# A change to a kernel

A Trainium2 kernel in Tile. Each change is traced through the code before it is run; then its result is given, and at the end why.

## The inputs

From the reference program:

~~~python
D_MODEL = 2048
BATCH = 1
SEQ = 256
DEPTH = 2
N_MIXERS = 3
PLE_DIM = 256
FFN_DIM = ((8 * D_MODEL + 3 * 256 - 1) // (3 * 256)) * 256
RMS_EPS = 1e-6
ROPE_THETA = 500000.0
NEG_INF = -1e30
FORCED_SCORE = 1e9
SSD_INNER = 2 * D_MODEL
SSD_HEAD_DIM = 64
SSD_HEADS = SSD_INNER // SSD_HEAD_DIM
SSD_GROUPS = 8
SSD_STATE = 128
SSD_CONV = 4
SSD_CHUNK = 128
SSD_CONV_DIM = SSD_INNER + 2 * SSD_GROUPS * SSD_STATE
SSD_PROJ = SSD_INNER + SSD_CONV_DIM + SSD_HEADS
LRU_WIDTH = D_MODEL
LRU_BLOCK_DIM = 256
LRU_BLOCKS = LRU_WIDTH // LRU_BLOCK_DIM
LRU_CONV = 4
LRU_C = 8.0
NSA_HEAD_DIM = 128
NSA_HEADS = D_MODEL // NSA_HEAD_DIM
NSA_KV_GROUPS = 4
NSA_HPG = NSA_HEADS // NSA_KV_GROUPS
NSA_QDIM = NSA_HEADS * NSA_HEAD_DIM
NSA_KVDIM = NSA_KV_GROUPS * NSA_HEAD_DIM
NSA_PROJ = NSA_QDIM + 6 * NSA_KVDIM + 3 * NSA_HEADS
ROT_DIM = NSA_HEAD_DIM // 4
CMP_LEN = 32
CMP_STRIDE = 16
SEL_LEN = 64
SEL_TOPK = 16
WINDOW = 512
Q_BLOCK = 128
N_NSA = DEPTH // N_MIXERS
~~~

The reference program's inputs, by name, type and shape:

~~~text
x: float32 [1, 256, 2048]
p: float32 [2, 1, 256, 256]
positions: int32 [1, 256]
norm_mix: float32 [2, 2048]
norm_ffn: float32 [2, 2048]
norm_ple: float32 [2, 2048]
w_ple_up: float32 [2, 256, 2048]
w_ple_gate: float32 [2, 2048, 2048]
w_ffn_in: float32 [2, 2048, 11264]
w_ffn_out: float32 [2, 5632, 2048]
norm_final: float32 [2048]
ssd_in_proj: float32 [1, 2048, 10304]
ssd_conv_w: float32 [1, 4, 6144]
ssd_conv_b: float32 [1, 6144]
ssd_dt_bias: float32 [1, 64]
ssd_a_log: float32 [1, 64]
ssd_d: float32 [1, 64]
ssd_norm: float32 [1, 4096]
ssd_out_proj: float32 [1, 4096, 2048]
lru_in_proj: float32 [1, 2048, 4096]
lru_conv_w: float32 [1, 4, 2048]
lru_conv_b: float32 [1, 2048]
lru_wa: float32 [1, 8, 256, 256]
lru_ba: float32 [1, 2048]
lru_wx: float32 [1, 8, 256, 256]
lru_bx: float32 [1, 2048]
lru_a_param: float32 [1, 2048]
lru_out_proj: float32 [1, 2048, 2048]
nsa_in_proj: float32 [0, 2048, 5168]
nsa_cmp_pe: float32 [0, 2, 32, 128]
nsa_cmp_w1: float32 [0, 2, 4096, 128]
nsa_cmp_w2: float32 [0, 2, 128, 128]
nsa_out_proj: float32 [0, 2048, 2048]
~~~

## The kernel

This version passes the check below.

~~~python
from collections import deque
from contextlib import ExitStack
import numpy as np
import concourse.bass as bass
import concourse.tile as tile
from concourse import mybir
from concourse._compat import with_exitstack
from concourse.masks import make_identity
F32 = mybir.dt.float32
F32R = mybir.dt.float32r
I32 = mybir.dt.int32
AF = mybir.ActivationFunctionType
ALU = mybir.AluOpType
P = 128
T = 256
D = 2048
KT = D // P
FFN = 5632
EPS = 1e-6
PW = 512
NB = PW // P
KG = 2
RUN = 16
_VEC = {}
_n = 0
for _name, _w in (
    ("norm_mix", 32), ("norm_ffn", 32), ("norm_ple", 32), ("norm_final", 16),
    ("ssd_cw", 4 * 48), ("ssd_cb", 48), ("ssd_norm", 32), ("ssd_d", 32),
    ("lru_cw", 64), ("lru_cb", 16), ("lru_ba", 16), ("lru_bx", 16), ("lru_ap", 16),
    ("dt_bias", 1), ("a_log", 1),
):
    _VEC[_name] = _n
    _n += _w
NVEC = _n
class Trunk:
    def __init__(self, ctx, tc):
        self.tc, self.nc = tc, tc.nc
        nc = self.nc
        pool = lambda name, bufs, **kw: ctx.enter_context(tc.tile_pool(name=name, bufs=bufs, **kw))
        self.const = pool("const", 1)
        self.act = pool("act", 48)
        self.wraw = pool("wraw", 5)
        self.wsp = pool("wsp", 4)
        self.tmp = pool("tmp", 2)
        self.ssd = pool("ssd", 2)
        self.ps = pool("ps", 8, space=bass.MemoryType.PSUM)
        self.side = deque()
        self.credit = 0.0
        self.last_table = None
        self.post = deque()
        c = self.const
        self.ident = c.tile([P, P], F32, name="ident")
        make_identity(nc, self.ident)
        self.identr = c.tile([P, P], F32R, name="identr")
        nc.vector.tensor_copy(self.identr, self.ident)
        self.sel = c.tile([P, 64], F32R, name="sel")
        nc.vector.tensor_tensor(self.sel, self.ident[:, :64], self.ident[:, 64:], ALU.add)
        self.ones = c.tile([P, P], F32, name="ones")
        nc.vector.memset(self.ones, 1.0)
        warm = c.tile([P, 1], F32, name="warm")
        nc.scalar.activation(warm, self.ones[:, :1], AF.Identity)
        mask = self.act.tile([P, 256], F32, name="mask", tag="a")
        nc.gpsimd.memset(mask, 0.0)
        for o in (0, P):
            nc.gpsimd.affine_select(
                out=mask[:, o:o + P], in_=mask[:, o:o + P],
                compare_op=ALU.is_ge, fill=-1e30, base=0, pattern=[[1, P]], channel_multiplier=-1)
        self.mask = c.tile([P, 256], F32R, name="maskr")
        nc.vector.tensor_copy(self.mask, mask)
        self.vecs = c.tile([P, NVEC], F32, name="vecs")
        self.h = c.tile([P, KT, T], F32, name="h")
    def vec(self, name, i=0):
        o = _VEC[name] + i
        return self.vecs[:, o:o + 1]
    def table(self, out, in_, func, **kw):
        i = self.nc.scalar.activation(out, in_, func, **kw).ins
        if self.last_table is not None:
            self.tc.add_manual_dep(
                i, self.last_table.name,
                mybir.DependencyInfo(mybir.DependencyClass.NoSync, mybir.DependencyReason.DATA),
                reason="table order")
        self.last_table = i
    def bank(self):
        return self.ps.tile([P, 512], F32, name="bank", tag="bank")
    @staticmethod
    def advance(queue):
        while queue:
            try:
                next(queue[0])
                return
            except StopIteration:
                queue.popleft()
    def pump(self, n):
        self.credit = min(self.credit + n, n + 1)
        while self.credit >= 1:
            self.credit -= 1
            self.advance(self.side)
    def drain_post(self):
        while self.post:
            self.advance(self.post)
    def drain_side(self):
        while self.side:
            self.advance(self.side)
    def split(self, src):
        nc = self.nc
        x = self.act.tile([P, 2 * T], F32R, name="x", tag="a")
        nc.scalar.copy(x[:, :T], src)
        nc.vector.tensor_tensor(x[:, T:], src, x[:, :T].bitcast(F32), ALU.subtract)
        return x
    def split_scaled(self, src, w):
        nc = self.nc
        x = self.act.tile([P, 2 * T], F32R, name="x", tag="a")
        nc.scalar.activation(x[:, :T], src, AF.Copy, scale=w)
        nc.vector.scalar_tensor_tensor(x[:, T:], src, w, x[:, :T].bitcast(F32), ALU.mult, ALU.subtract)
        return x
    def total(self, b, t=None):
        nc = self.nc
        s = self.tmp.tile([P, T], F32, name="s", tag="s", bufs=3)
        nc.scalar.copy(s, b[:, T:])
        if t is None:
            t = self.tmp.tile([P, T], F32, name="t", tag="t", bufs=7)
        nc.vector.tensor_tensor(t, b[:, :T], s, ALU.add)
        return t
    def totals(self, banks):
        return [self.total(b) for b in banks]
    def scaled(self, t, r):
        self.nc.vector.tensor_tensor(t, t, r, ALU.mult)
        return t
    def square_add(self, acc, src, first):
        nc = self.nc
        if first:
            nc.scalar.activation(acc, src, AF.Square)
        else:
            q = self.tmp.tile([P, T], F32, name="q", tag="q")
            nc.scalar.activation(q, src, AF.Square)
            nc.vector.tensor_tensor(acc, acc, q, ALU.add)
    def rstd(self, acc, n, out, wait=4, last=False):
        nc = self.nc
        yield
        yield
        b = self.bank()
        for c in range(2):
            for i, a in enumerate(acc):
                nc.tensor.matmul(b[:, c:c + 1], a[:, c * P:(c + 1) * P], self.ones[:, 0:1],
                                 start=c + i == 0, stop=i == len(acc) - 1, skip_group_check=True)
        st = lambda name, dt=F32: self.tmp.tile([P, 2], dt, name=name, tag=name)
        v, t, hv = st("rs_v"), st("rs_t"), st("rs_h")
        nc.vector.tensor_scalar(v, b[:, 0:2], 1.0 / n, EPS, ALU.mult, ALU.add)
        nc.vector.tensor_scalar(hv, v, -0.5, None, ALU.mult)
        y = st("rs_y", I32)
        cur = y.bitcast(F32)
        if last:
            self.table(t, v, AF.Sqrt)
            nc.vector.reciprocal(cur, t)
        else:
            g = st("rs_g", I32)
            nc.vector.tensor_scalar(g, v.bitcast(I32), 1, None, ALU.logical_shift_right)
            nc.vector.tensor_scalar(y, g, -1, 0x5F3759DF, ALU.mult, ALU.add)
        for i in range(1 if last else 3):
            nc.vector.tensor_tensor(t, cur, cur, ALU.mult)
            nc.vector.tensor_tensor(t, t, hv, ALU.mult)
            nxt = st(f"rs_y{i % 2}")
            nc.vector.scalar_tensor_tensor(nxt, t, 1.5, cur, ALU.add, ALU.mult)
            cur = nxt
        dg = self.tmp.tile([P, 2, P], F32, name="dg", tag="dg", bufs=1)
        for c in range(2):
            nc.vector.tensor_scalar(dg[:, c, :], self.ident, cur[:, c:c + 1], None, ALU.mult)
        for _ in range(wait):
            yield
        b2 = self.bank()
        for c in range(2):
            nc.tensor.matmul(b2[:, c * P:(c + 1) * P], self.ones, dg[:, c, :],
                             start=c == 0, stop=True, skip_group_check=True)
        if last:
            out.append(b2[:, :T])
        else:
            r = self.tmp.tile([P, T], F32, name="r", tag="r", bufs=3)
            nc.scalar.copy(r, b2[:, :T])
            out.append(r)
    def weights(self, w, width=PW, kt=KG, also=None):
        nc = self.nc
        raw = self.wraw.tile([P, kt, width], F32, name="raw", tag="raw")
        nc.sync.dma_start(raw, w)
        if also:
            also()
        n = max(1, 1024 // width)
        for k in range(0, kt, n):
            hi = self.wsp.tile([P, n, width], F32R, name="hi", tag="hi")
            lo = self.wsp.tile([P, n, width], F32R, name="lo", tag="lo")
            src = raw[:, k:k + n, :]
            nc.scalar.copy(hi, src)
            nc.vector.tensor_tensor(lo, src, hi.bitcast(F32), ALU.subtract)
            yield [(hi[:, i, :], lo[:, i, :]) for i in range(n)]
    def panel(self, w, xs, pump=1.4, kt=KG, nb=NB, pre=None, post=True, apart=False):
        nc = self.nc
        banks = [self.bank() for _ in range(nb)]
        nk = w.shape[0] * kt
        todo = []
        size = RUN // nb
        count = [0, 0]
        def product(j, k, part, lo):
            b, x, wt = banks[j], xs[k], part[lo][:, j * P:(j + 1) * P]
            if lo:
                nc.tensor.matmul(b[:, T:], wt, x[:, :T], start=False, stop=k == nk - 1, skip_group_check=True)
            else:
                nc.tensor.matmul(b, wt, x, start=k == 0, stop=False, skip_group_check=True)
            count[0] += 1 if lo else 2
            while count[0] >= 3 * nb * (count[1] + 1):
                count[1] += 1
                if post:
                    self.advance(self.post)
                self.pump(pump)
        def group(last):
            if last and apart:
                for j in range(nb):
                    for lo in (0, 1):
                        for k, part in todo:
                            product(j, k, part, lo)
            else:
                for k, part in todo:
                    for j in range(nb):
                        product(j, k, part, 0)
                order = [(j, k, part) for k, part in todo for j in range(nb)]
                if last:
                    order.sort(key=lambda o: o[0])
                for j, k, part in order:
                    product(j, k, part, 1)
            todo.clear()
        k = 0
        for g in range(w.shape[0]):
            for parts in self.weights(w[g], nb * P, kt, pre and (lambda: pre(g))):
                for part in parts:
                    todo.append((k, part))
                    k += 1
                    if len(todo) == size or k == nk:
                        group(k == nk)
        if post:
            self.drain_post()
        return banks
    def norm_block(self, i, norm, layer, square=True):
        hb = self.h[:, i, :]
        if i == 0:
            self.u = []
        if norm != "norm_final":
            self.u.append(self.split_scaled(hb, self.vec(norm, layer * KT + i)))
        if square:
            self.norm_square(i, norm == "norm_final" and i == KT - 1)
        if norm == "norm_final":
            self.nc.scalar.activation(hb, hb, AF.Copy, scale=self.vec(norm, i))
    def norm_square(self, i, apart=False):
        if i == 0 or apart:
            self.acc = [] if i == 0 else self.acc
            self.acc.append(self.tmp.tile([P, T], F32, name="acc", tag="acc"))
        self.square_add(self.acc[-1], self.h[:, i, :], i == 0 or apart)
    def norm_end(self, last=False):
        out, acc = [], self.acc
        yield from self.rstd(acc, D, out, last=last)
        self.r = out[0]
    def add_to_h(self, i, t):
        hb = self.h[:, i, :]
        self.nc.vector.tensor_tensor(hb, hb, t, ALU.add)
    def out_product(self, w, xs, norm, layer, pump=1.25, between=None, panels=range(D // PW)):
        for n in panels:
            if between:
                between(n)
            for j, t in enumerate(self.totals(self.panel(w[n], xs, pump))):
                self.add_to_h(n * NB + j, t)
                if norm:
                    self.norm_block(n * NB + j, norm, layer)
    def conv(self, t, cw, cb, ntap, i, out):
        nc = self.nc
        nc.scalar.activation(out, t, AF.Identity, bias=self.vec(cb, i), scale=self.vec(cw, 3 * ntap + i))
        for d in (1, 2, 3):
            nc.vector.scalar_tensor_tensor(out[:, d:], t[:, :T - d], self.vec(cw, (3 - d) * ntap + i),
                                           out[:, d:], ALU.mult, ALU.add)
    def softplus(self, v, n):
        nc = self.nc
        e, s, q, p = (self.act.tile([P, n], F32, name=f"sp{k}", tag="a") for k in range(4))
        nc.vector.tensor_scalar(s, v, -1.0, None, ALU.mult)
        nc.vector.tensor_tensor(s, s, v, ALU.min)
        self.table(e, s, AF.Exp)
        nc.vector.tensor_scalar(s, e, 2.0, None, ALU.add)
        nc.vector.reciprocal(s, s)
        nc.vector.tensor_tensor(s, s, e, ALU.mult)
        nc.vector.tensor_tensor(q, s, s, ALU.mult)
        nc.vector.tensor_scalar(p, q, 2.0 / 17.0, None, ALU.mult)
        for k in (15, 13, 11, 9, 7, 5, 3):
            nc.vector.scalar_tensor_tensor(p, p, 2.0 / k, q, ALU.add, ALU.mult)
        nc.vector.scalar_tensor_tensor(p, p, 2.0, s, ALU.add, ALU.mult)
        nc.vector.tensor_scalar(s, v, 0.0, None, ALU.max)
        nc.vector.tensor_tensor(p, p, s, ALU.add)
        return p
    def ssd_mixer(self, w_dt, w_in, w_out, load):
        nc = self.nc
        u = self.u = []
        pool = self.ssd
        bc = [self.act.tile([P, 2, T], F32, name=f"bc{i}", tag="a") for i in range(8)]
        y, done = {}, []
        def conv_silu(j, t, out):
            c = self.tmp.tile([P, T], F32, name="c", tag="c", bufs=3)
            self.conv(t, "ssd_cw", "ssd_cb", 48, j, c)
            self.table(out, c, AF.Silu)
        def bc_part(n, ts, first=False):
            if first:
                for i in range(0, KT, 4):
                    for k in range(i, i + 4):
                        self.norm_square(k)
                    yield
                yield from self.norm_end()
            for j, t in enumerate(ts):
                i = n * NB + j
                conv_silu(32 + i, self.scaled(t, self.r), bc[i // 2][:, i % 2, :])
                yield
                yield
        def dt_part(t):
            t = self.scaled(t, self.r)
            v = self.act.tile([P, T], F32, name="dt_v", tag="a")
            nc.vector.tensor_scalar(v, t, self.vec("dt_bias"), None, ALU.add)
            dt = self.softplus(v, T)
            yield
            a = pool.tile([P, 1], F32, name="a_neg", tag="a_neg", bufs=1)
            self.table(a, self.vec("a_log"), AF.Exp)
            nc.vector.tensor_scalar(a, a, -1.0, None, ALU.mult)
            adt = self.act.tile([P, T], F32, name="adt", tag="a")
            nc.vector.tensor_scalar(adt, dt, a, None, ALU.mult)
            cs = self.act.tile([P, 384], F32, name="cs", tag="a")
            for c in range(2):
                nc.vector.tensor_tensor_scan(cs[:, c * P:(c + 1) * P], self.ones, adt[:, c * P:(c + 1) * P],
                                             0.0, ALU.mult, ALU.add)
            nc.vector.tensor_scalar(cs[:, 256:], cs[:, P:256], cs[:, P - 1:P], None, ALU.add)
            csr = pool.tile([P, 384], F32R, name="csr", tag="csr", bufs=1)
            nc.scalar.copy(csr, cs)
            nc.vector.tensor_tensor(csr[64:, :], cs[64:, :], csr[64:, :].bitcast(F32), ALU.subtract)
            yield
            yield
            b = self.bank()
            for i, src in enumerate((dt[:, :P], dt[:, P:], cs[:, :P], cs[:, P:256])):
                nc.tensor.transpose(b[:, i * P:(i + 1) * P], src, self.ident)
            dts = pool.tile([P, 2, P], F32, name="dts", tag="dts", bufs=1)
            ncs = pool.tile([P, 2, P], F32, name="ncs", tag="ncs", bufs=1)
            nc.vector.tensor_copy(dts, b[:, :256])
            nc.vector.tensor_scalar(ncs, b[:, 256:], -1.0, None, ALU.mult)
            self.csr, self.dts, self.ncs = csr, dts, ncs
            yield
        def of0(t):
            return t[:, :384].rearrange("p (a b) -> p a b", a=3)[:, 0:3:2, :]
        def group(g, ts):
            xs = [self.act.tile([P, 2, T], F32, name=f"xs{i}", tag="a") for i in range(2)]
            xs = [t[:, i, :] for t in xs for i in range(2)]
            for j, t in enumerate(ts):
                conv_silu(g * NB + j, self.scaled(t, self.r), xs[j])
                yield
            b = self.bank()
            bt, ct = bc[g // 2][:, g % 2, :], bc[4 + g // 2][:, g % 2, :]
            nc.tensor.matmul(of0(b), bt[:, :P], ct, start=True, stop=True, skip_group_check=True)
            nc.tensor.matmul(b[:, P:256], bt[:, P:], ct[:, P:], start=False, stop=True, skip_group_check=True)
            cm = pool.tile([P, 384], F32, name="cm", tag="cm")
            nc.scalar.copy(cm, b[:, :384])
            xdt = []
            yield
            for c in range(2):
                yield
                b = self.bank()
                for j in range(NB):
                    nc.tensor.transpose(b[:, j * P:(j + 1) * P], xs[j][:, c * P:(c + 1) * P], self.ident)
                x = self.act.tile([P, PW], F32, name="xdt", tag="a")
                nc.vector.tensor_tensor(
                    x.rearrange("p (h c) -> p h c", h=8), b.rearrange("p (h c) -> p h c", h=8),
                    self.dts[:, c, g * 8:g * 8 + 8].unsqueeze(2).to_broadcast([P, 8, 64]), ALU.mult)
                xdt.append(x)
            yield
            es = []
            for j in range(NB + 1):
                cur, es = es, []
                if j < NB:
                    for hh in range(2):
                        hd = g * 8 + j * 2 + hh
                        rb = self.bank()
                        nc.tensor.matmul(rb[:, :256], self.identr, self.mask, start=True, stop=False,
                                         skip_group_check=True)
                        nc.tensor.matmul(rb[:, :384], self.sel[:, hd:hd + 1].to_broadcast([P, P]), self.csr,
                                         start=False, stop=True, skip_group_check=True)
                        e = pool.tile([P, 384], F32, name="e", tag="e", bufs=3)
                        self.table(of0(e), of0(rb), AF.Exp, bias=self.ncs[:, 0, hd:hd + 1])
                        self.table(e[:, P:256], rb[:, P:256], AF.Exp, bias=self.ncs[:, 1, hd:hd + 1])
                        nc.vector.tensor_tensor(e, e, cm, ALU.mult)
                        es.append(e)
                        yield
                if j > 0:
                    i = j - 1
                    yb = self.bank()
                    for hh, e in enumerate(cur):
                        ch = slice(i * P + hh * 64, i * P + hh * 64 + 64)
                        o = yb[hh * 64:hh * 64 + 64, :]
                        nc.tensor.matmul(o[:, :256], xdt[0][:, ch], of0(e), start=True, stop=False,
                                         skip_group_check=True)
                        nc.tensor.matmul(o[:, P:256], xdt[1][:, ch], e[:, P:256], start=False, stop=True,
                                         skip_group_check=True)
                    if i % 2 == 0:
                        y[g, i // 2] = self.act.tile([P, 2, T], F32, name="y", tag="a")
                    nc.vector.scalar_tensor_tensor(y[g, i // 2][:, i % 2, :], xs[i],
                                                   self.vec("ssd_d", g * NB + i), yb[:, :256],
                                                   ALU.mult, ALU.add)
                    if i == NB - 1:
                        done.append(g)
                    yield
        def gated(g, ts):
            while len(done) <= g:
                self.advance(self.side)
            acc = self.tmp.tile([P, T], F32, name="gacc", tag="gacc", bufs=1)
            for j, t in enumerate(ts):
                self.scaled(t, self.r)
                z = self.tmp.tile([P, T], F32, name="c", tag="c", bufs=3)
                self.table(z, t, AF.Silu)
                yj = y[g, j // 2][:, j % 2, :]
                nc.vector.tensor_tensor(yj, yj, z, ALU.mult)
                self.square_add(acc, yj, j == 0)
                yield
            out = []
            yield from self.rstd([acc], 512, out)
            for j in range(NB):
                t = self.tmp.tile([P, T], F32, name="c", tag="c", bufs=3)
                nc.vector.scalar_tensor_tensor(t, y[g, j // 2][:, j % 2, :], self.vec("ssd_norm", g * NB + j),
                                               out[0], ALU.mult, ALU.mult)
                yn.append(self.split(t))
                yield
        ts = self.totals(self.panel(w_in[18], u, pre=load))
        self.post.append(bc_part(2, ts, True))
        ts = self.totals(self.panel(w_in[19], u))
        self.post.append(bc_part(3, ts))
        ts = self.totals(self.panel(w_dt, u, kt=8, nb=1, post=False))
        self.side.append(dt_part(ts[0]))
        for n in (0, 1):
            ts = self.totals(self.panel(w_in[16 + n], u, pump=0.3))
            self.post.append(bc_part(n, ts))
        for g in range(8):
            ts = self.totals(self.panel(w_in[8 + g], u, pump=1.35))
            self.side.append(group(g, ts))
        yn = []
        for g in range(8):
            banks = self.panel(w_in[g], u)
            self.post.append(gated(g, self.totals(banks)))
        self.out_product(w_out, yn, "norm_ffn", 0)
    def lru_mixer(self, w_in, w_gates, w_out):
        nc, u = self.nc, self.u
        sp = self.softplus_neg_a()
        xc, xop = [], []
        def convs(n, ts):
            if n == 0:
                yield from self.norm_end()
            for j, t in enumerate(ts):
                self.scaled(t, self.r)
                i = n * NB + j
                if i % 2 == 0:
                    xc.append(self.act.tile([P, 2, T], F32, name="xc", tag="a"))
                c = xc[-1][:, i % 2, :]
                self.conv(t, "lru_cw", "lru_cb", 16, i, c)
                yield
                xop.append(self.split(c))
                yield
            self.side.append(gates(n))
        hs = []
        def gates(q):
            quad = lambda name: [t[:, i, :] for t in [
                self.act.tile([P, 2, T], F32, name=f"{name}{k}", tag="a") for k in range(2)] for i in range(2)]
            rt, it = quad("rt"), quad("it")
            for m, (bias, dst) in enumerate((("lru_ba", rt), ("lru_bx", it))):
                ws = [t for ts in self.weights(w_gates[q, m], T, 4) for t in ts]
                for blk in range(2):
                    for j in range(2):
                        b = self.bank()
                        for k in range(2):
                            hi, lo = ws[blk * 2 + k]
                            x = xop[q * 4 + blk * 2 + k]
                            nc.tensor.matmul(b, hi[:, j * P:(j + 1) * P], x,
                                             start=k == 0, stop=False, skip_group_check=True)
                            nc.tensor.matmul(b[:, T:], lo[:, j * P:(j + 1) * P], x[:, :T],
                                             start=False, stop=k == 1, skip_group_check=True)
                        t = self.total(b)
                        self.table(dst[blk * 2 + j], t, AF.Sigmoid,
                                             bias=self.vec(bias, q * 4 + blk * 2 + j))
                        yield
            th, at = quad("th"), quad("at")
            for j in range(4):
                i = q * 4 + j
                self.table(th[j], rt[j], AF.Tanh, scale=sp[1][:, i:i + 1])
            yield
            for j in range(4):
                i = q * 4 + j
                self.table(at[j], rt[j], AF.Exp, scale=sp[0][:, i:i + 1])
            yield
            for j in range(4):
                i = q * 4 + j
                a = at[j]
                e2 = self.tmp.tile([P, T], F32, name="c", tag="c", bufs=3)
                nc.vector.tensor_tensor(e2, a, a, ALU.mult)
                nc.vector.scalar_tensor_tensor(th[j], e2, 1.0, th[j], ALU.add, ALU.mult)
                nc.vector.tensor_tensor(it[j], it[j], xc[i // 2][:, i % 2, :], ALU.mult)
                yield
            for j in range(4):
                self.table(th[j], th[j], AF.Sqrt, scale=2.0 ** 60)
            yield
            for j in range(4):
                bt = th[j]
                nc.vector.scalar_tensor_tensor(bt, bt, 2.0 ** -30, it[j], ALU.mult, ALU.mult)
                if j % 2 == 0:
                    hs.append(self.act.tile([P, 2, T], F32, name="hs", tag="a"))
                nc.vector.tensor_tensor_scan(hs[-1][:, j % 2, :], at[j], bt, 0.0, ALU.mult, ALU.add)
                yield
        ys = [], []
        def gated(n, gt):
            for t in gt:
                self.table(t, self.scaled(t, self.r), AF.Gelu_apprx_tanh)
            yield
            for j, t in enumerate(gt):
                i = n * NB + j
                nc.vector.tensor_tensor(t, t, hs[i // 2][:, i % 2, :], ALU.mult)
                ys[n // 2].append(self.split(t))
                yield
        for kind, n in (("x", 0), ("x", 1), ("g", 0), ("x", 2), ("g", 1), ("x", 3), ("o", 0), ("o", 1),
                        ("g", 2), ("g", 3), ("o", 2), ("o", 3), ("o", 4), ("o", 5), ("o", 6), ("o", 7)):
            if kind == "x":
                self.post.append(convs(n, self.totals(self.panel(w_in[4 + n], u, pump=1.15))))
            elif kind == "g":
                gt = [self.act.tile([P, 2, T], F32, name=f"gt{i}", tag="a") for i in range(2)]
                gt = [t[:, i, :] for t in gt for i in range(2)]
                for b, t in zip(self.panel(w_in[n], u, pump=1.15), gt):
                    self.total(b, t)
                self.side.append(gated(n, gt))
            else:
                m = n // 4
                while len(ys[m]) < 8:
                    self.advance(self.side)
                self.out_product(w_out[:, 4 * m:4 * m + 4], ys[m], "norm_ffn" if m else None, 1,
                                 pump=0.8, panels=(n % 4,))
    def softplus_neg_a(self):
        nc, pool = self.nc, self.const
        v = pool.tile([P, KT], F32, name="ap_v")
        o = _VEC["lru_ap"]
        nc.vector.tensor_scalar(v, self.vecs[:, o:o + KT], -1.0, None, ALU.mult)
        p = self.softplus(v, KT)
        neg = pool.tile([P, KT], F32, name="ap_neg")
        pos = pool.tile([P, KT], F32, name="ap_pos")
        nc.vector.tensor_scalar(neg, p, -8.0, None, ALU.mult)
        nc.vector.tensor_scalar(pos, p, 8.0, None, ALU.mult)
        return neg, pos
    def ffn(self, layer, w_in, w_out, between):
        nc, u = self.nc, self.u
        def gate(ts, gs, first):
            if first:
                yield from self.norm_end()
            for t in ts:
                s = self.tmp.tile([P, T], F32, name="sg", tag="sg", bufs=4)
                self.table(s, self.scaled(t, self.r), AF.Silu)
                nc.vector.tensor_tensor(s, s, self.r, ALU.mult)
                gs.append(s)
                yield
        def hidden(ts, gs, hid):
            for t, s in zip(ts, gs):
                nc.vector.tensor_tensor(t, t, s, ALU.mult)
                hid.append(self.split(t))
                yield
        for g0, g1 in ((0, 6), (6, 11)):
            hid = []
            for n in range(g0, g1):
                gs = []
                self.post.append(gate(self.totals(self.panel(w_in[2 * n], u)), gs, n == 0))
                self.post.append(hidden(self.totals(self.panel(w_in[2 * n + 1], u)), gs, hid))
            last = g1 == 11
            self.out_product(w_out[:, 2 * g0:2 * g1], hid, "norm_ple" if last else None, layer,
                             between=between if last else None)
    def ple_up(self, n, w_up, pt, up):
        for j, b in enumerate(self.panel(w_up[n], pt, kt=2)):
            if j % 2 == 0:
                up.append(self.act.tile([P, 2, T], F32, name="up", tag="a"))
            self.total(b, up[-1][:, j % 2, :])
    def ple(self, w_gate, up, norm, nlayer):
        nc, u = self.nc, self.u
        def gate(n, ts):
            if n == 0:
                yield from self.norm_end()
            for j, t in enumerate(ts):
                i = n * NB + j
                self.table(t, self.scaled(t, self.r), AF.Sigmoid)
                nc.vector.tensor_tensor(t, t, up[i // 2][:, i % 2, :], ALU.mult)
                self.add_to_h(i, t)
                self.norm_block(i, norm, nlayer)
                yield
                yield
                yield
        for n in range(D // PW):
            last = norm == "norm_final" and n == D // PW - 1
            ts = self.totals(self.panel(w_gate[n], u, apart=last))
            self.post.append(gate(n, ts))
        self.drain_post()
@with_exitstack
def trunk(ctx, tc, xT, pT, vecs, w_dt, w_ssd_in, w_ssd_out, w_lru_in, w_lru_gates, w_lru_out,
          w_ffn_in, w_ffn_out, w_ple_up, w_ple_gate, out):
    nc = tc.nc
    k = Trunk(ctx, tc)
    def load(g):
        if g == 0:
            nc.sync.dma_start(k.vecs[:, :32], vecs[:, :32])
        nc.sync.dma_start(k.h[:, g * 2:g * 2 + 2, :], xT[:, g * 2:g * 2 + 2, :])
        if g == 7:
            nc.sync.dma_start(k.vecs[:, 32:], vecs[:, 32:])
        for i in range(g * 2, g * 2 + 2):
            k.u.append(k.split_scaled(k.h[:, i, :], k.vec("norm_mix", i)))
    for layer in range(2):
        if layer == 0:
            k.ssd_mixer(w_dt, w_ssd_in, w_ssd_out, load)
        else:
            k.lru_mixer(w_lru_in, w_lru_gates, w_lru_out)
        up, ops = [], []
        def between(n):
            if n == 0:
                pt = k.act.tile([P, 2, T], F32, name="pt", tag="a")
                nc.sync.dma_start(pt, pT[:, layer])
                ops.extend(k.split(pt[:, i, :]) for i in range(2))
            elif n == 1:
                k.ple_up(0, w_ple_up[layer], ops, up)
                k.ple_up(1, w_ple_up[layer], ops, up)
            elif n == 2:
                k.ple_up(2, w_ple_up[layer], ops, up)
                k.ple_up(3, w_ple_up[layer], ops, up)
        k.ffn(layer, w_ffn_in[layer], w_ffn_out[layer], between)
        k.ple(w_ple_gate[layer], up, "norm_final" if layer else "norm_mix", 1 - layer)
    for _ in k.norm_end(True):
        pass
    i = 0
    for n in (1, 2, 3, 4, 4, 2):
        o = k.h[:, i:i + n, :]
        nc.vector.tensor_tensor(o, o, k.r.unsqueeze(1).to_broadcast([P, n, T]), ALU.mult)
        nc.sync.dma_start(out[:, i:i + n, :], o)
        i += n
def _tiles(w, kg=KG, pw=PW):
    k, n = w.shape
    return np.ascontiguousarray(w.reshape(k // (P * kg), kg, P, n // pw, pw).transpose(3, 0, 2, 1, 4))
def _cols(v):
    return v.reshape(-1, P).T
def _layout(a):
    f = {}
    x = a["x"][0]
    f["xT"] = x.reshape(T, KT, P).transpose(2, 1, 0)
    f["pT"] = a["p"][:, 0].reshape(2, T, 2, P).transpose(3, 0, 2, 1)
    heads = lambda v: np.concatenate([v, v]).reshape(P, 1)
    vec = {
        "norm_mix": _cols(a["norm_mix"]), "norm_ffn": _cols(a["norm_ffn"]), "norm_ple": _cols(a["norm_ple"]),
        "norm_final": _cols(a["norm_final"]), "ssd_cw": _cols(a["ssd_conv_w"][0]),
        "ssd_cb": _cols(a["ssd_conv_b"][0]), "ssd_norm": _cols(a["ssd_norm"][0]),
        "ssd_d": _cols(np.repeat(a["ssd_d"][0], 64)), "lru_cw": _cols(a["lru_conv_w"][0]),
        "lru_cb": _cols(a["lru_conv_b"][0]), "lru_ba": _cols(a["lru_ba"][0]), "lru_bx": _cols(a["lru_bx"][0]),
        "lru_ap": _cols(a["lru_a_param"][0]), "dt_bias": heads(a["ssd_dt_bias"][0]),
        "a_log": heads(a["ssd_a_log"][0]),
    }
    f["vecs"] = np.concatenate([vec[n] for n in _VEC], axis=1)
    w = a["ssd_in_proj"][0]
    dt = w[:, 10240:]
    f["w_dt"] = np.concatenate([dt, dt], axis=1).reshape(2, 8, P, P).transpose(0, 2, 1, 3)
    f["w_ssd_in"] = _tiles(w[:, :10240])
    f["w_ssd_out"] = _tiles(a["ssd_out_proj"][0])
    f["w_lru_in"] = _tiles(a["lru_in_proj"][0])
    g = np.stack([a["lru_wa"][0], a["lru_wx"][0]])
    f["w_lru_gates"] = g.reshape(2, 4, 4, P, T).transpose(1, 0, 3, 2, 4)
    f["w_lru_out"] = _tiles(a["lru_out_proj"][0])
    fi = a["w_ffn_in"].reshape(2, D, 2, 11, PW).transpose(0, 1, 3, 2, 4).reshape(2, D, 2 * FFN)
    f["w_ffn_in"] = np.stack([_tiles(fi[i]) for i in range(2)])
    f["w_ffn_out"] = np.stack([_tiles(a["w_ffn_out"][i]) for i in range(2)])
    f["w_ple_up"] = np.stack([_tiles(a["w_ple_up"][i], 2) for i in range(2)])
    f["w_ple_gate"] = np.stack([_tiles(a["w_ple_gate"][i]) for i in range(2)])
    return {n: np.ascontiguousarray(v) for n, v in f.items()}
def kernel(**inputs):
    import concourse.bacc as bacc
    from concourse.bass_utils import run_bass_kernel_spmd
    nc = bacc.Bacc("TRN2", target_bir_lowering=False, num_devices=1)
    arrays, args = {}, {}
    for name, v in _layout({n: np.asarray(v) for n, v in inputs.items()}).items():
        arrays[f"in_{name}_dram"] = v
        args[name] = nc.dram_tensor(f"in_{name}_dram", v.shape, mybir.dt.from_np(v.dtype),
                                    kind="ExternalInput").ap()
    out = nc.dram_tensor("out_0_dram", (P, KT, T), F32, kind="ExternalOutput").ap()
    with tile.TileContext(nc) as tc:
        trunk(tc, out=out, **args)
    r = run_bass_kernel_spmd(nc, [arrays], core_ids=[0])
    y = r.results[0]["out_0_dram"]
    return np.ascontiguousarray(y.transpose(2, 1, 0).reshape(1, T, D))
~~~

## The check

Each version is built for the chip and then run in the instruction-level simulator with its race detector on. The run must end, and the outputs must be finite and agree with the reference within bounds. A version can fail by a data race, a semaphore race, a deadlock, NaN or inf, wrong values, a read of memory that it has not written, or a refusal by the build. The simulator fills memory that was never written with NaN and refuses most reads of bytes that still belong to an earlier tile. Tile gives a tile its slot at its first write; tiles of one tag take their slots in the order in which the code first writes them, while other ready work may be reordered; a deadlock over slots is found when the kernel is built.

## Change 1, to the kernel above

~~~diff
--- before.py
+++ after.py
@@ -51,22 +51,17 @@
         c = self.const
         self.ident = c.tile([P, P], F32, name="ident")
         make_identity(nc, self.ident)
-        self.identr = c.tile([P, P], F32R, name="identr")
-        nc.vector.tensor_copy(self.identr, self.ident)
         self.sel = c.tile([P, 64], F32R, name="sel")
         nc.vector.tensor_tensor(self.sel, self.ident[:, :64], self.ident[:, 64:], ALU.add)
         self.ones = c.tile([P, P], F32, name="ones")
         nc.vector.memset(self.ones, 1.0)
         warm = c.tile([P, 1], F32, name="warm")
         nc.scalar.activation(warm, self.ones[:, :1], AF.Identity)
-        mask = self.act.tile([P, 256], F32, name="mask", tag="a")
-        nc.gpsimd.memset(mask, 0.0)
-        for o in (0, P):
-            nc.gpsimd.affine_select(
-                out=mask[:, o:o + P], in_=mask[:, o:o + P],
-                compare_op=ALU.is_ge, fill=-1e30, base=0, pattern=[[1, P]], channel_multiplier=-1)
-        self.mask = c.tile([P, 256], F32R, name="maskr")
-        nc.vector.tensor_copy(self.mask, mask)
+        self.mask = c.tile([P, P], F32, name="mask")
+        nc.gpsimd.memset(self.mask, 1.0)
+        nc.gpsimd.affine_select(
+            out=self.mask, in_=self.mask,
+            compare_op=ALU.is_ge, fill=0.0, base=0, pattern=[[1, P]], channel_multiplier=-1)
         self.vecs = c.tile([P, NVEC], F32, name="vecs")
         self.h = c.tile([P, KT, T], F32, name="h")
     def vec(self, name, i=0):
@@ -355,7 +350,10 @@
             nc.tensor.matmul(of0(b), bt[:, :P], ct, start=True, stop=True, skip_group_check=True)
             nc.tensor.matmul(b[:, P:256], bt[:, P:], ct[:, P:], start=False, stop=True, skip_group_check=True)
             cm = pool.tile([P, 384], F32, name="cm", tag="cm")
-            nc.scalar.copy(cm, b[:, :384])
+            nc.vector.tensor_tensor(
+                cm[:, :256].rearrange("p (a b) -> p a b", a=2), b[:, :256].rearrange("p (a b) -> p a b", a=2),
+                self.mask.unsqueeze(1).to_broadcast([P, 2, P]), ALU.mult)
+            nc.scalar.copy(cm[:, 256:], b[:, 256:384])
             xdt = []
             yield
             for c in range(2):
@@ -369,41 +367,43 @@
                     self.dts[:, c, g * 8:g * 8 + 8].unsqueeze(2).to_broadcast([P, 8, 64]), ALU.mult)
                 xdt.append(x)
             yield
-            es = []
-            for j in range(NB + 1):
-                cur, es = es, []
-                if j < NB:
+            def decays(j):
+                for hh in range(2):
+                    hd = g * 8 + j * 2 + hh
+                    rb = self.bank()
+                    nc.tensor.matmul(rb[:, :384], self.sel[:, hd:hd + 1].to_broadcast([P, P]), self.csr,
+                                     start=True, stop=True, skip_group_check=True)
+                    e = pool.tile([P, 384], F32, name="e", tag="e", bufs=7)
+                    self.table(of0(e), of0(rb), AF.Exp, bias=self.ncs[:, 0, hd:hd + 1])
+                    self.table(e[:, P:256], rb[:, P:256], AF.Exp, bias=self.ncs[:, 1, hd:hd + 1])
+                    nc.vector.scalar_tensor_tensor(e, e, 1.0, cm, ALU.min, ALU.mult)
+                    es.append(e)
+                    yield
+            def outputs(j):
+                yb = self.bank()
+                for i in (j, j + 1):
                     for hh in range(2):
-                        hd = g * 8 + j * 2 + hh
-                        rb = self.bank()
-                        nc.tensor.matmul(rb[:, :256], self.identr, self.mask, start=True, stop=False,
-                                         skip_group_check=True)
-                        nc.tensor.matmul(rb[:, :384], self.sel[:, hd:hd + 1].to_broadcast([P, P]), self.csr,
-                                         start=False, stop=True, skip_group_check=True)
-                        e = pool.tile([P, 384], F32, name="e", tag="e", bufs=3)
-                        self.table(of0(e), of0(rb), AF.Exp, bias=self.ncs[:, 0, hd:hd + 1])
-                        self.table(e[:, P:256], rb[:, P:256], AF.Exp, bias=self.ncs[:, 1, hd:hd + 1])
-                        nc.vector.tensor_tensor(e, e, cm, ALU.mult)
-                        es.append(e)
-                        yield
-                if j > 0:
-                    i = j - 1
-                    yb = self.bank()
-                    for hh, e in enumerate(cur):
+                        e = es[i * 2 + hh]
                         ch = slice(i * P + hh * 64, i * P + hh * 64 + 64)
-                        o = yb[hh * 64:hh * 64 + 64, :]
-                        nc.tensor.matmul(o[:, :256], xdt[0][:, ch], of0(e), start=True, stop=False,
+                        o = yb[hh * 64:hh * 64 + 64, (i - j) * T:(i - j + 1) * T]
+                        nc.tensor.matmul(o, xdt[0][:, ch], of0(e), start=i == j, stop=False,
                                          skip_group_check=True)
                         nc.tensor.matmul(o[:, P:256], xdt[1][:, ch], e[:, P:256], start=False, stop=True,
                                          skip_group_check=True)
-                    if i % 2 == 0:
-                        y[g, i // 2] = self.act.tile([P, 2, T], F32, name="y", tag="a")
-                    nc.vector.scalar_tensor_tensor(y[g, i // 2][:, i % 2, :], xs[i],
-                                                   self.vec("ssd_d", g * NB + i), yb[:, :256],
+                y[g, j // 2] = self.act.tile([P, 2, T], F32, name="y", tag="a")
+                for i in (j, j + 1):
+                    nc.vector.scalar_tensor_tensor(y[g, j // 2][:, i - j, :], xs[i],
+                                                   self.vec("ssd_d", g * NB + i), yb[:, (i - j) * T:(i - j + 1) * T],
                                                    ALU.mult, ALU.add)
-                    if i == NB - 1:
-                        done.append(g)
                     yield
+            es = []
+            yield from decays(0)
+            yield from decays(1)
+            yield from decays(2)
+            yield from outputs(0)
+            yield from decays(3)
+            yield from outputs(2)
+            done.append(g)
         def gated(g, ts):
             while len(done) <= g:
                 self.advance(self.side)
@@ -672,7 +672,7 @@
 def kernel(**inputs):
     import concourse.bacc as bacc
     from concourse.bass_utils import run_bass_kernel_spmd
-    nc = bacc.Bacc("TRN2", target_bir_lowering=False, num_devices=1)
+    nc = bacc.Bacc("TRN2", target_bir_lowering=False, num_devices=1, dynamic_dma_scratch_size=1024)
     arrays, args = {}, {}
     for name, v in _layout({n: np.asarray(v) for n, v in inputs.items()}).items():
         arrays[f"in_{name}_dram"] = v
~~~

### Trace

1. The diff, hunk by hunk.
 - Constants: `identr` and the F32R `maskr` (-1e30 fill, 256 wide) go, with the temporary `mask` of tag "a". `self.mask` becomes [128,128] F32, 1.0 or 0.0.
 - `cm`: one copy becomes a masked VectorE multiply over columns 0:256 and a ScalarE copy of 256:384.
 - Decay loop: becomes `decays(j)` and `outputs(j)`; tag "e" goes from 3 to 7 slots; the mask matmul into `rb` goes; `yb` now carries two heads-pairs of 256 columns in one bank; `done.append(g)` moves after the last yield.
 - `Bacc` gets `dynamic_dma_scratch_size=1024`.

2. Is a removed name still read? `identr` was read only by the first matmul into `rb`, which is removed. `self.mask` is now read only in the `cm` multiply. Its bytes come from `nc.gpsimd.memset(self.mask, 1.0)` and the in-place `affine_select`, both before any group. Tile orders the VectorE read after them through its access tracking. The tile is in the bufs=1 pool under its own name, so nothing replaces it.

3. Mask orientation. `pattern=[[1, P]], channel_multiplier=-1`, base 0, `is_ge`: the value is column minus partition, kept at 1.0 when t >= s and filled with 0.0 otherwise. The old fill hit the same entries.
 `of0` takes blocks 0 and 2 of 384 columns: 0:128 (source chunk 0, target 0) and 256:384 (source 0, target 1). Columns 128:256 hold source 1, target 1. The diagonal blocks are therefore exactly 0:256, and the new view `a=2` applies the [128,128] mask to both. Columns 256:384 need no mask and are copied. All 384 columns of `cm` are written.

4. Operands of the `cm` multiply. One input is PSUM fp32, the other is an SBUF broadcast with step 0 in the middle dim, and the output is SBUF. The Trainium skill's PSUM page limits VectorE to one PSUM tensor input; there is one. ScalarE and VectorE both read this bank, which could collide, but Tile serializes two engines on one bank of a tensor. No GpSimd instruction touches PSUM.

5. `rb` without the mask. `nc.tensor.matmul(rb[:, :384], ..., start=True, stop=True)` writes all 384 columns from a cleared bank; both Exp calls read only those columns. For t >= s the value is unchanged, since 0.0 used to be added.
 For t < s the exponent cs_t - cs_s is now positive, as `adt` is negative. Could Exp overflow? Over 127 steps it may pass 88 if dt·exp(a_log) averages above about 0.7; the inputs' ranges are not printed. The result would be +inf in `e`. The next line is `scalar_tensor_tensor(e, e, 1.0, cm, ALU.min, ALU.mult)`: min(inf, 1.0) = 1.0, then times 0.0 gives 0.0. Without the min, inf·0 would be NaN; the min precedes the multiply. The exponent itself is finite, so Exp cannot give NaN. For t >= s the exponent is at most about 0, so clamping at 1 alters at most rounding. In the 256:384 block the same holds. What remains is an inf held for one instruction in `e`, which matters only if the check rejects intermediate infs; its stated demand is on outputs.

6. "e" slots, by hand. decays(0), (1), (2) write e0..e5 in slots 0..5. outputs(0) reads e0..e3. decays(3) writes e6 in slot 6 and e7 in slot 0. e0's last readers, outputs(0)'s matmuls, are already emitted, so the slot frees. outputs(2) reads e4..e7, all live. With 7 slots the maximum live is e4..e7 plus earlier ones being released. The next group's e0 goes to slot 1, whose reader also precedes it. `advance` runs only `queue[0]`, so two groups never interleave. No cycle arises.

7. `es` is assigned after the nested defs but before `decays(0)` is started, so the closure cell is bound. Its index `i * 2 + hh` runs 0..3 for outputs(0) and 4..7 for outputs(2), matching append order.

8. `yb` bits, outputs(0). i=0, hh=0: o is partitions 0:64, columns 0:256, `start=i == j` true. By the Trainium skill's PSUM page this clears the whole 2 KiB bank over quadrants 0 and 1, then sets bits for columns 0:256. The second matmul adds on columns 128:256. hh=1 does the same on quadrants 2 and 3, leaving quadrants 0 and 1 alone.
 i=1: columns 256:512, start False. Bits there were cleared by the same quadrants' start, so the first matmul overwrites, and the next adds on 384:512, since `o` is already sliced and `o[:, P:256]` is relative. Could the i=0 start run after an i=1 matmul? Both are TensorE on one bank of one tile, for which Tile keeps queue order, and the Trainium skill's PSUM page says matmuls complete in program order. The bank is exactly 512 fp32 columns. Every column is written before its VectorE read.

9. `yb` is now held across one yield: the i=j add is emitted, then the yield, then the i=j+1 add. Could bank slots run out? At that point a panel holds 4 banks, `yb` 1, and another post generator's bank is read in the same step it is filled. That is 6 of 8. At a panel's end `totals` emits its releases before the next panel's first matmul, so the next 4 fit beside `yb`. Slots suffice.

10. Yields and `done`. Old: 8 decay plus 4 output yields. New: 8 plus 2·2, the same 12, so pacing holds. `done.append(g)` now runs on the resumption that ends the generator; `advance` catches StopIteration, pops and continues. For g=7 the queue empties after the append, so `while len(done) <= g` ends.

11. Tag "a", 48 slots. Late in the groups: u 16, bc 8, y up to 16, xs 2 and xdt 2 make 44. The next group's prior xs and xdt are released by emitted instructions. Each panel pumps 16·1.35 = 21.6 against 20 yields a group, so group 7 finishes near gated panel 0 as before. The first y pair of a group is first written slightly later than before, which does not raise the peak.

12. Space in bytes per partition. act 98304; wraw 20480; wsp 32768; tmp about 27072; ssd: e 10752, csr 1536, dts and ncs 2048, cm 3072, a_neg 32, so 17440; const about 20584. Total about 216648. With a 16 KiB scratch the limit is about 212,800, which this passes by about 3,800. With the scratch at 1024, read as bytes per partition, the limit is about 228,200, leaving about 11.5 KB. The SWDGE rings are what shrinks; every `dma_start` printed is on `nc.sync`, which is HWDGE and has no SBUF ring. The constructor's own checks on that size are not printed.

13. Weighing. No ordering, slot or shape fault appeared. The riskiest new access is the start=False half of `yb`, closed by `start=i == j` clearing that bank's quadrants first. The riskiest value is the overflow of Exp, closed by `ALU.min` before `ALU.mult`; a check on intermediate infs would be the likeliest failure. The forecast is a pass.

Verdict before the run: it passes the check (chance of passing: 80 in 100).

### Result

The version produced NaN or inf.

~~~text
NonfiniteError: dt.float32@bank_1628_set:[[512, 128], [256, 2], [1, 128]]_acted has 130 nonfinite elements, 0.396728515625%
~~~

## Trying a fix

Step 5 found this, and step 13 named it likeliest. The printed pattern, `[[512, 128], [256, 2], [1, 128]]`, is `of0(rb)`, and `_acted` marks its Exp result; 130 of 32768 elements is 0.396728515625%. `ALU.min` comes too late, so the exponent needs clamping before Exp.

~~~diff
--- before.py
+++ after.py
@@ -375,7 +375,8 @@
                                      start=True, stop=True, skip_group_check=True)
                     e = pool.tile([P, 384], F32, name="e", tag="e", bufs=7)
-                    self.table(of0(e), of0(rb), AF.Exp, bias=self.ncs[:, 0, hd:hd + 1])
-                    self.table(e[:, P:256], rb[:, P:256], AF.Exp, bias=self.ncs[:, 1, hd:hd + 1])
-                    nc.vector.scalar_tensor_tensor(e, e, 1.0, cm, ALU.min, ALU.mult)
+                    nc.vector.tensor_scalar(of0(e), of0(rb), self.ncs[:, 0, hd:hd + 1], 0.0, ALU.add, ALU.min)
+                    nc.vector.tensor_scalar(e[:, P:256], rb[:, P:256], self.ncs[:, 1, hd:hd + 1], 0.0, ALU.add, ALU.min)
+                    self.table(e, e, AF.Exp)
+                    nc.vector.tensor_tensor(e, e, cm, ALU.mult)
                     es.append(e)
                     yield
~~~

Both blocks of exponents are formed in `e` and clamped at 0.0 before Exp, so every result stays near or below 1, and the masked entries become finite times 0.0. All 384 columns are written before Exp. No tile or slot is added. The new risks are a `tensor_scalar` that mixes a pointer scalar with an immediate, and a later fault, such as in the two halves of `yb`, that this one hid. Both look small. Chance of passing: 90 in 100.

The patched version passed the check.

The run confirms that with both exponents held at or below 0.0 the version passes, slots and the new `yb` halves included; it was not run on a chip. The patch cures the fault and keeps the mask matmul out. It gives up the bias fused into Exp and puts two more VectorE passes per head before it. Clamping at any positive bound below 88 would also do, since `cm` zeroes the masked entries.

## Why change 1 failed

The deciding rule comes from the simulator's message: a nonfinite result of one activation fails, whatever later instructions do with it. Before the change, the matmul of `identr` with `mask` put -1e30 into `rb` wherever t < s, ahead of Exp, so those entries came out as 0.

By the code, a chip would be unharmed by the failing version: min(inf, 1.0) is 1.0, and times 0.0 it is 0.0. That was not run.

The trace in hindsight. Step 5 found the mechanism and set it aside with "which matters only if the check rejects intermediate infs; its stated demand is on outputs". The check also lists "NaN or inf" as a failure by itself, apart from wrong values. Step 13 ranked this as the likeliest failure yet forecast a pass.

Step 5 also left the overflow open because input ranges are not printed. Two printed lines pointed to it: the old `fill=-1e30`, applied ahead of Exp, and the new `ALU.min` with 1.0, which is needless unless an inf is expected, since `cm` already turns any finite value for t < s into 0.0. The patched version bounds the exponent instead, and so needs no min after Exp.

Step 6 gives the maximum of live "e" tiles wrongly: when outputs(0) starts, e0 to e5 are all live, six of the seven slots. They still fit, so its conclusion stands.

Step 12's "about 216648" leaves the 2184 bytes of `vecs` unpadded. Padded to a multiple of 32 they are 2208 and the total is 216672, which changes no conclusion. The pass of the patched version, which leaves the slots, banks and scratch size as they were, shows no second fault behind the first.

To carry over. When a change moves a causal mask from before an Exp to after it, bound the exponent on the masked side: under a check that rejects inf on the way, a later clamp and zero multiply do not save the activation's own result.
